# A change to a kernel

A Trainium2 kernel in raw Bass. Each change is traced through the code before it is run; then its result is given, and at the end why.

## The inputs

From the reference program:

~~~python
D_MODEL = 1024
BATCH = 1
SEQ = 512
DEPTH = 1
D_FF = 2816
RMS_EPS = 1e-6
N_DIR = 2
D_HYENA = 512
HYENA_ORDER = 2
HYENA_BANDS = 16
HYENA_EMB = 2 * HYENA_BANDS + 1
HYENA_FFN = 64
HYENA_MIN_DECAY = abs(math.log(1e-2)) / 1.5
HYENA_MAX_DECAY = abs(math.log(1e-2)) / 0.3
FILTER_EPS = 1e-6
D_RWKV = 512
RWKV_HEAD = 64
RWKV_HEADS = D_RWKV // RWKV_HEAD
DECAY_LORA = 64
AAA_LORA = 64
GATE_LORA = 160
GN_EPS = 64e-5
N_HY_IN = 3 * D_HYENA
N_RW_IN = 3 * D_RWKV + N_DIR * (DECAY_LORA + AAA_LORA) + GATE_LORA
N_GATE = 2 * D_MODEL
N_IN = N_HY_IN + N_RW_IN + N_GATE
DEPTH_2 = 2
N_A = DEPTH_2 // 2
N_B = DEPTH_2 - N_A
A_HEADS = 8
A_QK_DIM = D_MODEL // 2 // A_HEADS
A_V_DIM = D_MODEL // A_HEADS
A_QK_W = A_HEADS * A_QK_DIM
A_V_W = A_HEADS * A_V_DIM
A_IN_WIDTH = 2 * A_QK_W + A_V_W + 2 * A_HEADS + A_V_W
A_CHUNK = 128
B_HEADS = 8
B_Q_LORA = 384
B_KV_LORA = 256
B_NOPE = 128
B_ROPE = 64
B_V = 128
B_QBLOCK = 128
ROPE_THETA = 10000.0
D_FF_2 = 4 * D_MODEL
EPS = 1e-6
def setup_inputs(seed=0):
    out = dict(first_inputs(seed))
    for name, value in second_inputs(seed + 1).items():
        if name != "x":
            out[name + "_2"] = value
    return out
def setup_inputs(seed=0):
    import zlib
    import numpy as np
    out = dict(_drawn_inputs(seed))
    spreads = {}
    factors = {'rw_w2': 3.657,
     'rw_k_k': 5.124,
     'rw_k_a': 3.487,
     'rw_ln_w': 4.85,
     'rw_ln_b': 8.0,
     'ffn2_norm': 3.066,
     'norm_g_2': 3.071,
     'a_head_g_2': 8.0,
     'kv_ada_b_2': 3.66,
     'kv_norm_g_2': 8.0,
     'kv_latent_g_2': 8.0,
     'b_q_latent_g_2': 8.0}
    for name, (base, spread) in spreads.items():
        noise = np.random.default_rng([zlib.crc32(name.encode()), seed]).standard_normal(out[name].shape)
        drawn = base * np.exp(spread * noise) if base else spread * noise
        out[name] = __import__('jax').numpy.asarray(drawn.astype(out[name].dtype))
    for name, factor in factors.items():
        out[name] = (out[name] * factor).astype(out[name].dtype)
    return out
~~~

## The kernel

This version passes the check below. Parts that the changes do not touch are left out, as marked.

~~~python
import math
from contextlib import ExitStack
import numpy as np
import concourse.bass as bass
from concourse import mybir
F32 = mybir.dt.float32
F32R = mybir.dt.float32r
ACT = mybir.ActivationFunctionType
ALU = mybir.AluOpType
AX = mybir.AxisListType
P = 128
D = 1024
L = 512
DT = D // P
TT = L // P
D_FF = 2816
D_HY = 512
# ... lines 18 to 38 left out
NOPE = 128
ROPE = 64
# ... lines 41 to 59 left out
for _name, _rows, _ in VECTORS:
# ... lines 61 to 64 left out
ROW_TILES = -(-_at // P)
# ... lines 66 to 69 left out
        self.sem, self.n = sem, 0
# ... lines 71 to 84 left out
                def _(pool):
                    pool.sem_clear(range(first, last + 1))
# ... lines 87 to 92 left out
        sem = stack.enter_context(nc.semaphore(name))
# ... lines 94 to 96 left out
def opened(nc, stack, tag, n=MOST_SEMAPHORES):
    Semaphores.room(nc, n)
    sb = lambda name, shape: stack.enter_context(nc.sbuf_tensor(f"{tag}_{name}", shape, F32))
    pb = lambda name, shape: stack.enter_context(nc.psum_tensor(f"{tag}_{name}", shape, F32))
    sem = lambda name: Semaphores.take(nc, stack, f"{tag}_{name}")
    return sb, pb, sem
def keep_clock(nc, e, out, n):
    for _ in range(n):
# ... lines 105 to 112 left out
        sb, pb, sem = opened(nc, s, "init")
        rows = sb("rows", [P, ROW_TILES, P])
        xin = sb("xin", [P, TT, D])
        ps = pb("ps", [P, 8, L])
        rows_zero, rows_in, x_in, tables_in = sem("rows_zero"), sem("rows_in"), sem("x_in"), sem("tables_in")
        vec_t, vec_c, x_t, x_c = sem("vec_t"), sem("vec_c"), sem("x_t"), sem("x_c")
        block = s.enter_context(nc.Block())
# ... lines 120 to 136 left out
        for row, k, width, src in pieces:
# ... lines 138 to 142 left out
        def _(sp):
            xv = I["x"][0].rearrange("(t p) d -> p t d", p=P)
            sp.dma_start(e.ident[:, :], I["c_ident"]).then_inc(tables_in, 16)
            sp.dma_start(e.heads[:, :], I["c_heads"]).then_inc(tables_in, 16)
            for t in range(TT):
                sp.dma_start(xin[:, t, :], xv[:, t, :]).then_inc(x_in, 16)
            sp.wait_ge(rows_zero, 1)
            for row, k, width, src in split:
                sp.dma_start(rows[row % P:row % P + k, row // P, 0:width], src).then_inc(rows_in, 16)
        @block.vector
        def _(dve):
            nc.vector.memset(rows[:, :, :], 0.0).then_inc(rows_zero, 1)
            nc.vector.memset(e.ones[:, :], 1.0)
            nc.vector.memset(e.eps[:, :], EPS)
            for k in range(DT):
                dve.wait_ge(x_t, k + 1)
                nc.vector.tensor_copy(e.x[:, k, :], ps[:, k % 4, :]).then_inc(x_c, 1)
            dve.wait_ge(vec_t, 1)
            nc.vector.tensor_copy(e.cols[:, :], ps[:, 4, 0:ROW_TILES * P]).then_inc(vec_c, 1)
        @block.tensor
        def _(pe):
            pe.wait_ge(tables_in, 32)
            pe.wait_ge(x_in, 16 * TT)
            for k in range(DT):
                if k >= 4:
                    pe.wait_ge(x_c, k - 3)
                for t in range(TT):
                    last = nc.tensor.transpose(ps[:, k % 4, t * P:(t + 1) * P],
                                               xin[:, t, k * P:(k + 1) * P], e.ident[:, :])
                last.then_inc(x_t, 1)
            pe.wait_ge(rows_in, 16 * len(split))
            for r in range(ROW_TILES):
                last = nc.tensor.transpose(ps[:, 4, r * P:(r + 1) * P], rows[:, r, :], e.ident[:, :])
            last.then_inc(vec_t, 1)
def norm_programs(nc, e, sb, pb, sem, src, n, hi, lo, gain, shift=None, scale=None, root=None,
                  known=False, scratch=None, pair=None, tag="n"):
    N = SimpleParts()
    N.count = n
    sq = scratch if scratch is not None else sb(f"{tag}_sq", [P, 4, L])
    pair = pair if pair is not None else sb(f"{tag}_pair", [P, 2, L])
    t, rs = sq[:, 0:3, :], sq[:, 3, :] if root is None else root
    u, turn = (pair, 2) if shift is not None else (t, 3)
    g1 = sb(f"{tag}_g1", [P, n])
    ps = pb(f"{tag}_ps", [P, L])
    sq_ready, pair_ready, summed = sem(f"{tag}_sq"), sem(f"{tag}_pair"), sem(f"{tag}_summed")
    inv_ready, rs_ready, steps = sem(f"{tag}_inv"), sem(f"{tag}_rs"), sem(f"{tag}_steps")
# ... lines 189 to 266 left out
def cut_programs(nc, e, sb, pb, sem, src, n, hi, lo, scratch=None):
# ... lines 268 to 285 left out
    nothing = lambda eng: None
# ... lines 287 to 294 left out
        self.func, self.factor, self.gate, self.taps, self.parts, self.side = func, factor, gate, taps, parts, side
        self.feeds, self.of_tile, self.padded = None, {}, padded
class Norm:
    def __init__(self, src, n, gain, dst=None, work=None, kind="parts", shift=None, scale=None, gate=None,
                 onto=None, root=None, known=False, fed=None, grown=None):
        self.src, self.n, self.gain, self.dst, self.work, self.kind = src, n, gain, dst, work, kind
        self.shift, self.scale, self.gate, self.onto = shift, scale, gate, onto
# ... lines 302 to 305 left out
    def __init__(self, src, n, dst, fed=None):
        self.src, self.n, self.dst, self.fed, self.kind, self.shift = src, n, dst, fed, "parts", None
# ... lines 308 to 317 left out
def lay_out(steps, ahead=0):
    done, over, act_out, dve_out, uses, merged = (Count() for _ in range(6))
    squares, norms, pieces, grown_even, grown_odd, his, los_dve, los_pool = (Count() for _ in range(8))
    taps, saves, halves, sides, columns = (Count() for _ in range(5))
# ... lines 322 to 399 left out
    def __init__(self, steps, raw, n=2):
        self.steps, self.items, self.raw, self.n = steps, lay_out(steps, n), raw, n
# ... lines 402 to 406 left out
def dense_buffers(nc, stack, tag, raw=None):
    b = Kept()
    b.raw = ring_memory(nc, stack, tag) if raw is None else raw
    b.wh, b.wl = (stack.enter_context(nc.sbuf_tensor(f"{tag}_{n}", [P, 2, 2 * DT * P], F32R)) for n in ("wh", "wl"))
    b.f = stack.enter_context(nc.sbuf_tensor(f"{tag}_f", [P, 4, L], F32))
    b.sq = b.f[:, 0:3, :]
    b.root = stack.enter_context(nc.sbuf_tensor(f"{tag}_sd", [P, 2, P], F32))
    b.g = stack.enter_context(nc.sbuf_tensor(f"{tag}_g", [P, 4, DT], F32))
    return b
def dense(nc, e, tag, steps, buf, guest=None, ahead=None):
# ... lines 417 to 420 left out
        sb, pb, sem = opened(nc, s, tag, 40)
        raw, wh, wl, f, sq, sd = buf.raw, buf.wh, buf.wl, buf.f, buf.sq, buf.root
        ps, sums, rs = pb("ps", [P, 4, L]), pb("sums", [P, L]), pb("rs", [P, L])
# ... lines 424 to 427 left out
        squared, summed, rooted, inverted, spread = (sem("squared"), sem("summed"), sem("rooted"), sem("inverted"),
                                                     sem("spread"))
        pieces, grown_even, grown_odd = sem("pieces"), sem("grown_even"), sem("grown_odd")
        hi_out, lo_dve, lo_pool, saved, steps_done = (sem("hi_out"), sem("lo_dve"), sem("lo_pool"), sem("saved"),
                                                      sem("steps"))
# ... lines 433 to 441 left out
        block = s.enter_context(nc.Block())
# ... lines 443 to 477 left out
        def _(sp):
            if beside:
                beside.sync(sp, -1)
            for it in items[begun:]:
                st = it.gemm
                if it.n >= 2:
                    sp.wait_ge(lo_ready, it.n - 1)
                ks = slice(it.k0, it.k1)
                if it.pair:
                    wv = st.w.rearrange("(k p) (two n) -> p k two n", p=P, two=2)
                    for t in range(2):
                        sp.dma_start(slot(raw, it)[:, :, t * P:(t + 1) * P],
                                     wv[:, ks, t, it.gi * P:(it.gi + 1) * P]).then_inc(loaded[it.n % 2], 16)
                else:
                    sp.dma_start(slot(raw, it), weights_of(it)).then_inc(loaded[it.n % 2], 16)
                if beside:
                    beside.sync(sp, it.n)
# ... lines 495 to 948 left out
def normed(nc, e, src, n, x, gain, shift=None, scale=None, root=None, known=False, scratch=None, pair=None, tag="n"):
# ... lines 950 to 954 left out
        sb, pb, sem = opened(nc, s, tag)
        loaded = sem("loaded")
        block = s.enter_context(nc.Block())
        @block.sync
        def _(sp):
            for dst, src in pairs:
                sp.dma_start(dst, src).then_inc(loaded, 16)
            sp.wait_ge(loaded, 16 * len(pairs))
# ... lines 963 to 967 left out
    half = np.arange(P) // CH
# ... lines 969 to 1016 left out
        ps = pb("f_ps", [FILT, 2, L])
        loaded, spectra_in, tables_in = sem("f_loaded"), sem("f_spectra_in"), sem("f_tables_in")
        z_ready, y_ready, sin_ready, steps = sem("f_z"), sem("f_y"), sem("f_sin"), sem("f_steps")
# ... lines 1020 to 1083 left out
        sb, pb, sem = opened(nc, s, "hys")
# ... lines 1085 to 1087 left out
        sq, total = sb("sq", [P, 2, 2, D_HY]), sb("total", [P, 2, D_HY])
# ... lines 1089 to 1091 left out
        ps = pb("ps", [P, 2, D_HY])
# ... lines 1093 to 1096 left out
        added, summed = sem("added"), sem("summed")
        inv_ready, k_done, k_out = sem("inv_ready"), sem("k_done"), sem("k_out")
        even_out, steps, back_in = sem("even_out"), sem("steps"), sem("back_in")
        block = s.enter_context(nc.Block())
        @block.sync
        def _(sp):
            sp.wait_ge(k_done, N)
            for dst, src in back_tables:
                sp.dma_start(dst, src).then_inc(back_in, 16)
            sp.wait_ge(back_in, 16 * len(back_tables))
# ... lines 1107 to 1241 left out
def hyena_long_convs(nc, e, uc, z2, cos, sin, cosT, sinT, spec, rcol, ahead):
    HALF = D_HY // 2
    CT = HT // 2
    M = TT // 2
# ... lines 1246 to 1248 left out
    source, gate, result = (v, x1), (x1, x2), (x1, z2)
    with ExitStack() as s:
        sb, pb, sem = opened(nc, s, "hyl")
# ... lines 1252 to 1261 left out
        turned, zt_ready, f_done, even_out = sem("turned"), sem("zt_ready"), sem("f_done"), sem("even_out")
# ... lines 1263 to 1266 left out
        block = s.enter_context(nc.Block())
        @block.sync
        def _(sp):
            ahead.load(sp, arrived)
            ahead.arrive(sp, arrived)
        @block.tensor
        def _(pe):
            def turn(u):
                o, half = UNITS[u]
                if u >= 2:
                    pe.wait_ge(gated, CT * (u - 1))
                for b in range(2):
                    if u > 0:
                        pe.wait_ge(zt_ready, 2 * (u - 1) + b + 1)
                    for i in range(2):
                        at = i * 2 * P + b
                        for c in range(CT):
                            last = nc.tensor.transpose(pt[:, b, i * HALF + c * P:i * HALF + (c + 1) * P],
                                                       source[o][:, CT * half + c, at:at + 2 * P - 1:2], e.ident[:, :])
                    last.then_inc(turned, 1)
# ... lines 1287 to 1328 left out
        def _(act):
            def bias(u):
# ... lines 1331 to 1426 left out
    steps = [norm, Gemm(I["w_in"][:, 0:N_HY], DT, h, n, "copy", dst=u, parts=norm,
                        taps=(lambda j: uc[:, j, :], at("hy_conv_w", n), at("hy_conv_w", 0), at("hy_conv_w", 2 * n),
                              at("hy_conv_b", 0)))]
# ... lines 1430 to 1446 left out
        last = nc.vector.tensor_copy(pick[:, c, 2 * c:2 * c + 2], e.heads[:, 0:P:CH])
# ... lines 1448 to 1450 left out
def rwkv_features(nc, e, I, rkv, lora, lw, a, g, kk, bonus, grown, tables):
    r, k, v = rkv[:, 0:RT, :], rkv[:, RT:2 * RT, :], rkv[:, 2 * RT:3 * RT, :]
    us = lora
    WD, AD, GD = 0, 1, 2
    rest = N_RW - MU_ROWS * P
    with ExitStack() as s:
        sb, pb, sem = opened(nc, s, "rwf")
# ... lines 1458 to 1460 left out
        sq = sb("sq", [P, RT, L])
# ... lines 1462 to 1465 left out
        ps = pb("ps", [P, 4, L])
        pn = pb("pn", [P, RT, L])
        loaded, act_in, done, taken = sem("loaded"), sem("act_in"), sem("done"), sem("taken")
        kks_ready, sq_ready, n_done, n_root, steps = sem("kks"), sem("sq"), sem("n_done"), sem("n_root"), sem("steps")
        rk_ready, b_done, b_out = sem("rk"), sem("b_done"), sem("b_out")
        picked, spread_in, inv_ready, wide, kk_ready = sem("picked"), sem("spread_in"), sem("inv"), sem("wide"), sem("kk")
        tables_in = sem("tables_in")
        block = s.enter_context(nc.Block())
        @block.sync
        def _(sp):
            load_spread(sp, I, spread).then_inc(spread_in, 16)
            sp.dma_start(w2[:, :], I["rw_w2"].rearrange("d r c -> (d r) c")).then_inc(loaded, 16)
            sp.dma_start(a2[:, :], I["rw_a2"].rearrange("d r c -> (d r) c")).then_inc(loaded, 16)
            sp.dma_start(g2[:, :], I["rw_g2"][0:P, :]).then_inc(loaded, 16)
            sp.dma_start(g2b[:, :], I["rw_g2"][P:P + rest, :]).then_inc(loaded, 16)
            for dst, table in tables:
                sp.dma_start(dst, table).then_inc(tables_in, 16)
            sp.wait_ge(tables_in, 16 * len(tables))
# ... lines 1484 to 1486 left out
        def _(pe):
# ... lines 1488 to 1493 left out
            for n, (kind, d, c) in enumerate(jobs):
# ... lines 1495 to 1510 left out
                else:
                    wt, src = (w2, WD) if kind == "w" else (a2, AD)
# ... lines 1513 to 1522 left out
        def _(act):
            for c in range(RT):
                nc.scalar.activation(sq[:, c, :], k[:, c, :], ACT.Square, scale=col(e, "rw_k_k", c))\
                    .then_inc(sq_ready, 1)
            act.wait_ge(n_done, 1)
            nc.scalar.activation(nrm[:, :], pn[0:2 * RT, 0, :], ACT.Sqrt).then_inc(n_root, 1)
            nc.scalar.activation(us[:, WD, :], us[:, WD, :], ACT.Tanh).then_inc(act_in, 1)
            nc.scalar.activation(us[:, GD, :], us[:, GD, :], ACT.Sigmoid).then_inc(act_in, 1)
            nc.scalar.activation(us[0:rest, GD + 1, :], us[0:rest, GD + 1, :], ACT.Sigmoid).then_inc(act_in, 1)
            for n, (kind, d, c) in enumerate(jobs):
                act.wait_ge(done, n + 1)
                if kind == "g":
                    ins = nc.scalar.activation(g[:, c, :], ps[:, n % 4, :], ACT.Copy)
                else:
                    dst, bias = (lw, "rw_w0") if kind == "w" else (a, "rw_a0")
                    ins = nc.scalar.activation(dst[:, d, :, c, :], ps[:, n % 4, :].rearrange("p (q i) -> p q i", i=QL),
                                               ACT.Sigmoid, bias=col(e, bias, d * RT + c))
                ins.then_inc(taken, 1)
        @block.gpsimd
        def _(pool):
            for c in range(RT):
                nc.gpsimd.tensor_scalar(kks[:, c, :], k[:, c, :], col(e, "rw_k_k", c), None, ALU.mult)\
                    .then_inc(kks_ready, 1)
# ... lines 1546 to 1580 left out
QCH = QL // CH
# ... lines 1582 to 1585 left out
def rwkv_scan(nc, e, I, rkv, lw, a, kk, y, g, bonus, rest, reset, scan_mask, levels):
# ... lines 1587 to 1590 left out
    with ExitStack() as s:
        sb, pb, sem = opened(nc, s, "rws", 45)
# ... lines 1593 to 1602 left out
        bank = [pb(f"bank{i}", [P, RT * QCH, CH]) for i in range(4)]
# ... lines 1604 to 1606 left out
        logs_done, exps_done, kd_done, scaled, steps = (sem("logs_done"), sem("exps_done"), sem("kd_done"),
                                                        sem("scaled"), sem("steps"))
# ... lines 1609 to 1616 left out
        block = s.enter_context(nc.Block())
# ... lines 1618 to 1630 left out
        def _(pool):
            for u in range(U):
                d, n = units[u]
                au = a[:, d, n, :, :]
                if u > 0:
                    pool.wait_ge(scaled, u)
                for c in range(RT):
                    ins = nc.gpsimd.tensor_scalar(kd[:, c, :], au[:, c, :], col(e, "rw_k_a", c), col_at(rest, c),
                                                  ALU.mult, ALU.add)
                ins.then_inc(kd_done, 1)
                pool.wait_ge(kd_done, 3 * u + 1)
                nc.gpsimd.tensor_tensor(kd[:, :, :], kd[:, :, :], of_unit(k, u), ALU.mult).then_inc(kd_done, 1)
                nc.gpsimd.tensor_tensor(kka[:, :, :], of_unit(kk, u), au, ALU.mult).then_inc(kd_done, 1)
            for c in range(RT):
                pool.wait_ge(biased, c + 1)
                nc.gpsimd.tensor_tensor(bonus[:, c, :], bonus[:, c, :], g[:, c, :], ALU.mult)
        @block.tensor
        def _(pe):
# ... lines 1649 to 1719 left out
            def turned(u):
# ... lines 1721 to 1857 left out
        def _(dve):
# ... lines 1859 to 1876 left out
            def scale(u, part):
# ... lines 1878 to 1896 left out
            def begin(u, part):
                d = units[u][0]
                wide = [P, RT * QCH, CH]
# ... lines 1900 to 2016 left out
def rwkv_group_norm(nc, e, I, y, bonus, g, ahead):
    with ExitStack() as s:
        sb, pb, sem = opened(nc, s, "rwn")
        cen, sq, rs = sb("cen", [P, RT, L]), sb("sq", [P, RT, L]), sb("rs", [2 * RT, L])
        pick, spread = sb("pick", [P, RT, 2 * RT]), sb("spread", [2 * RT, 2 * RT, CH])
        ps, pv, wide = pb("ps", [P, 2, L]), pb("pv", [P, L]), pb("wide", [P, RT, L])
        m_done, cen_ready, sq_ready, v_done = sem("m_done"), sem("cen"), sem("sq"), sem("v_done")
        inv_ready, rs_ready, steps, arrived = sem("inv"), sem("rs_ready"), sem("steps"), sem("arrived")
        picked, spread_in, widened, weighted = sem("picked"), sem("spread_in"), sem("widened"), sem("weighted")
        block = s.enter_context(nc.Block())
        @block.sync
        def _(sp):
            load_spread(sp, I, spread).then_inc(spread_in, 16)
            ahead.load(sp, arrived)
            ahead.arrive(sp, arrived)
        @block.tensor
        def _(pe):
            for c in range(RT):
                if c >= 2:
                    pe.wait_ge(cen_ready, c - 1)
                nc.tensor.matmul(ps[:, c % 2, :], e.heads[:, :], y[:, c, :], start=True, stop=True).then_inc(m_done, 1)
            pe.wait_ge(picked, 2)
            for c in range(RT):
                pe.wait_ge(sq_ready, c + 1)
                last = nc.tensor.matmul(pv[0:2 * RT, :], pick[:, c, :], sq[:, c, :], start=c == 0, stop=c == RT - 1)
            last.then_inc(v_done, 1)
            keep_clock(nc, e, wide[:, RT - 1, :], 8)
            pe.wait_ge(spread_in, 16)
            pe.wait_ge(rs_ready, 1)
            for c in range(RT):
                nc.tensor.matmul(wide[:, c, :], spread[:, 2 * c:2 * c + 2, :], rs[:, :], start=True, stop=True)\
                    .then_inc(widened, 1)
        @block.scalar
        def _(act):
            for c in range(RT):
                act.wait_ge(cen_ready, c + 1)
                nc.scalar.activation(sq[:, c, :], cen[:, c, :], ACT.Square).then_inc(sq_ready, 1)
            act.wait_ge(inv_ready, 1)
            nc.scalar.activation(rs[:, :], rs[:, :], ACT.Sqrt).then_inc(rs_ready, 1)
# ... lines 2056 to 2081 left out
def rwkv_branch(nc, e, I, rkv, y):
    halves = lambda at: floats(e, at, 8).rearrange("p a n -> p (a n)")\
# ... lines 2084 to 2087 left out
        sb, _, _ = opened(nc, s, "rw", 0)
# ... lines 2089 to 2095 left out
def prepare_columns(nc, e):
    with ExitStack() as s:
        sb, pb, sem = opened(nc, s, "columns")
        summed = sem("summed")
        block = s.enter_context(nc.Block())
        n, mu = MU_ROWS + 1, COL["rw_mu"]
        @block.scalar
        def _(act):
            nc.scalar.activation(e.cond[:, :], e.cols[:, COL["c_2"]:COL["c_2"] + DT], ACT.Silu)
        @block.vector
        def _(dve):
            nc.vector.tensor_tensor(e.shift_keep[:, :], e.cols[:, mu:mu + n], e.cols[:, mu + n:mu + 2 * n],
                                    ALU.add).then_inc(summed, 1)
            dve.wait_ge(summed, 1)
            nc.vector.tensor_scalar(e.shift_keep[:, :], e.shift_keep[:, :], -1.0, 1.0, ALU.mult, ALU.add)
def mlstm_gates(nc, e, I, h, rows, ccol, cosr, sinr, beside, behind):
    H = A_HEADS
    def programs(sb, pb, sem, links):
# ... lines 2114 to 2117 left out
        ones, zeros, ig, f, af, m, F, M = (floats(e, at, 1)[0:H, 0, :] for at in (39, 0, 1, 2, 3, 4, 5, 6))
# ... lines 2119 to 2121 left out
        dve_done, turned, hi_ready, lo_ready = sem("g_dve_done"), sem("g_turned"), sem("g_hi_ready"), sem("g_lo_ready")
        r_ready, abs_ready, c_ready, steps = sem("g_r"), sem("g_abs"), sem("g_c"), sem("g_steps")
# ... lines 2124 to 2180 left out
        def dve(eng, at):
# ... lines 2182 to 2198 left out
            if at == first + 3:
# ... lines 2200 to 2205 left out
                nc.vector.tensor_scalar(rows[:, 0, :], M[:, :], -1.0, None, ALU.mult).then_inc(dve_done, 1)
# ... lines 2207 to 2212 left out
def mlstm_heads(nc, e, I, qk, v, rows, ccol, out, og, ahead):
    H, W = A_HEADS, P + 1
    group_of = {h: g for g, hs in enumerate(MH_GROUPS) for h in hs}
    left = [h for h in range(H) if h not in MH_TURNS.values()]
    with ExitStack() as s:
        sb, pb, sem = opened(nc, s, "mh", 34)
        sel, causal = sb("sel", [H, H, P]), sb("causal", [P, P])
        dT, pT = sb("dT", [P, 3, L]), sb("pT", [P, 3, L])
        negM, sq = sb("negM", [P, 2, L]), sb("sq", [P, P])
# ... lines 2222 to 2227 left out
        used, taken, squared, steps = sem("used"), sem("taken"), sem("squared"), sem("steps")
        floors, floors_out, ones_ready = sem("floors"), sem("floors_out"), sem("ones_ready")
        inv_ready, rs_ready, scaled, turned = sem("inv"), sem("rs_ready"), sem("scaled"), sem("turned")
        gated, arrived = sem("gated"), sem("arrived")
        block = s.enter_context(nc.Block())
# ... lines 2233 to 2236 left out
        def _(sp):
            sp.dma_start(sel[:, :, :], I["c_sel"].rearrange("k (h p) -> k h p", h=H)).then_inc(loaded, 16)
            sp.dma_start(causal[:, :], I["c_causal"]).then_inc(loaded, 16)
            ahead.load(sp, arrived)
            ahead.arrive(sp, arrived)
        @block.tensor
        def _(pe):
            def broadcast(h):
                if h > 0:
                    pe.wait_ge(rows_out, h)
                nc.tensor.matmul(pm[:, :], sel[:, h, :], rows[:, 0, :], start=True, stop=True).then_inc(rows_done, 1)
# ... lines 2248 to 2254 left out
            def turn(k):
                pe.wait_ge(scaled, k + 1)
                if k > 0:
                    pe.wait_ge(gated, k)
                for i in range(TT):
                    last = nc.tensor.transpose(pt[:, i * P:(i + 1) * P], outT[:, k, i, 0:P], e.ident[:, :])
                last.then_inc(turned, 1)
# ... lines 2262 to 2272 left out
            for n, (h, j) in enumerate(units):
# ... lines 2274 to 2280 left out
                if j == 0 and h >= 2:
                    pe.wait_ge(taken, h - 1)
# ... lines 2283 to 2290 left out
        def _(act):
            def take_rows(h):
# ... lines 2293 to 2295 left out
                nc.scalar.activation(negM[:, h % 2, :], pm[:, :], ACT.Copy).then_inc(rows_out, 1)
            def take_head(h):
                act.wait_ge(used, TT * (h + 1))
                nc.scalar.activation(outT[:, h, :, :].rearrange("p (b i) n -> p b i n", b=2), blocks_of(h), ACT.Copy)\
                    .then_inc(taken, 1)
            def squares(h):
                act.wait_ge(taken, h + 1)
                for i in range(TT):
                    if TT * h + i > 0:
                        act.wait_ge(squared, TT * h + i)
                    nc.scalar.activation(sq[:, :], outT[:, h, i, 0:P], ACT.Square, accum_out=mean[:, h, i:i + 1])\
                        .then_inc(squared, 1)
            def root(g):
# ... lines 2309 to 2311 left out
                nc.scalar.activation(part, part, ACT.Sqrt).then_inc(rs_ready, 1)
            act.wait_ge(floors, 1)
            nc.scalar.activation(fcol[:, :, :], pt[:, 0:TT * H].rearrange("p (t h) -> p t h", h=H), ACT.Copy)\
# ... lines 2315 to 2331 left out
        def _(dve):
# ... lines 2333 to 2335 left out
            def columns(h):
                d, m, c = outT[:, h, :, P], mag[:, h % 2, :], rs[:, h, :]
                dve.wait_ge(taken, h + 1)
# ... lines 2339 to 2341 left out
                dve.wait_ge(squared, TT * (h + 1))
# ... lines 2343 to 2345 left out
                if h == hs[-1]:
                    part = rs[:, hs[0]:h + 1, :]
                    nc.vector.reciprocal(part, part).then_inc(inv_ready, 1)
            def scale(k):
                dve.wait_ge(rs_ready, group_of[k] + 1)
                d = outT[:, k, :, 0:P]
                nc.vector.tensor_tensor(d, d, rs[:, k, :].unsqueeze(2).to_broadcast([P, TT, P]), ALU.mult)\
                    .then_inc(scaled, 1)
            def gate(k):
                dve.wait_ge(turned, k + 1)
# ... lines 2356 to 2369 left out
            for n, (h, j) in enumerate(units):
# ... lines 2371 to 2380 left out
                if waiting:
                    gate(waiting.pop())
                if (h, j) in MH_TURNS:
                    scale(MH_TURNS[h, j])
                    waiting.append(MH_TURNS[h, j])
            for k in waiting:
                gate(k)
            columns(H - 1)
            for k in left:
                scale(k)
            for k in left:
                gate(k)
        @block.gpsimd
        def _(pool):
            pool.wait_ge(loaded, 32)
            for n, (h, j) in enumerate(units):
                pool.wait_ge(p_ready, n + 1)
                diag = pT[:, n % 3, j * P:(j + 1) * P]
                nc.gpsimd.tensor_tensor(diag, diag, causal[:, :], ALU.mult).then_inc(p_masked, 1)
# ... lines 2400 to 2407 left out
        nc.tensor.matmul(ps, wh(k), xh(k), start=k == 0, stop=False)
        nc.tensor.matmul(ps, wh(k), xl(k), start=False, stop=False)
        last = nc.tensor.matmul(ps, wl(k), xh(k), start=False, stop=k == kt - 1)
    return last
def mla_keys_a(nc, e, I, hk, before, ckv, cosr, sinr, kr, raw_kv, split_kv):
    widths = (ROPE, P, P)
    with ExitStack() as s:
        sb, pb, sem = opened(nc, s, "ka", 34)
        raw = [sb(f"raw{j}", [P, DT, n]) for j, n in enumerate(widths)]
        wh, wl = ([s.enter_context(nc.sbuf_tensor(f"ka_{p}{j}", [P, DT, n], F32R)) for j, n in enumerate(widths)]
                  for p in ("wh", "wl"))
        t = floats(e, 35, 4)[0:32, :, :]
        ps = pb("ps", [P, 4, L])
        loaded = [sem(f"loaded{j}") for j in range(3)]
        kv_in = [sem("k_in"), sem("v_in")]
        hi_ready, lo_ready, done, steps = sem("hi_ready"), sem("lo_ready"), sem("done"), sem("steps")
# ... lines 2424 to 2428 left out
        def _(sp):
            w = I["kv_w_a_2"].rearrange("(k p) n -> p k n", p=P)
            for j, at in enumerate((KV_LORA, 0, P)):
                sp.dma_start(raw[j][:, :, :], w[:, :, at:at + widths[j]]).then_inc(loaded[j], 16)
            kv_b = I["kv_w_b_2"].rearrange("(k p) (h two n) -> p k h two n", p=P, h=B_HEADS, two=2)
            for i in range(2):
                for k in range(2):
                    sp.dma_start(raw_kv[i][:, k, :, :], kv_b[:, k, :, i, :]).then_inc(kv_in[i], 16)
        @block.tensor
        def _(pe):
            out = [ps[0:n, j, :] for j, n in enumerate(widths)]
            keep_clock(nc, e, ps[:, 3, :], 12)
            pe.wait_ge(hi_ready, 3)
            for k in range(DT):
                first.wait_part(pe, k)
                for j in range(3):
                    nc.tensor.matmul(out[j], wh[j][:, k, :], hk[0][:, k, :], start=k == 0, stop=False)
                    nc.tensor.matmul(out[j], wh[j][:, k, :], hk[1][:, k, :], start=False, stop=False)
            for j in range(3):
                pe.wait_ge(lo_ready, j + 1)
                for k in range(DT):
                    last = nc.tensor.matmul(out[j], wl[j][:, k, :], hk[0][:, k, :], start=False, stop=k == DT - 1)
                last.then_inc(done, 1)
        @block.scalar
        def _(act):
            for j in range(3):
                act.wait_ge(loaded[j], 16)
                nc.scalar.activation(wh[j][:, :, :], raw[j][:, :, :], ACT.Copy).then_inc(hi_ready, 1)
            first.act[0](act)
            for i in range(2):
                act.wait_ge(kv_in[i], 32)
                nc.scalar.activation(split_kv[i][0][:, :, :, :], raw_kv[i][:, :, :, :], ACT.Copy).then_inc(kv_hi, 1)
            for j in range(2):
                act.wait_ge(done, j + 2)
                nc.scalar.activation(ckv[:, j, :], ps[:, 1 + j, :], ACT.Copy)
# ... lines 2464 to 2483 left out
def mla_keys_queries(nc, e, I, cp, split_kv, kv_norm, qp, q_norm, cosr, sinr, kn, v, qn, qr):
    H, KT = B_HEADS, Q_LORA // P
# ... lines 2486 to 2488 left out
    with ExitStack() as s:
        sb, pb, sem = opened(nc, s, "kq", 44)
        raw = e.nc.alloc_sbuf_tensor_at("kq_raw", [P, KT, H, NOPE + ROPE], F32, offset=e.arena_at + 16 * L * 4)[:, :, :, :]
        wh, wl = (s.enter_context(nc.sbuf_tensor(f"kq_{n}", [P, KT, H, NOPE], F32R)) for n in ("wh", "wl"))
# ... lines 2493 to 2495 left out
        loaded, w_hi, w_lo, done, taken = sem("loaded"), sem("w_hi"), sem("w_lo"), sem("done"), sem("taken")
        turned, steps = sem("turned"), sem("steps")
        kvn, qnm = kv_norm(sb, pb, sem), q_norm(sb, pb, sem)
        block = s.enter_context(nc.Block())
        ropes_of = lambda k: raw[:, k, :, NOPE:NOPE + ROPE].rearrange("p h (two n) -> p two h n", two=2)
        @block.sync
        def _(sp):
            sp.dma_start(raw[:, :, :, :], I["b_w_q_b_2"][0].rearrange("(k p) (h n) -> p k h n", p=P, h=H))\
                .then_inc(loaded, 16)
        @block.gpsimd
        def _(pool):
            kvn.pool(pool)
            qnm.pool(pool)
        @block.tensor
        def _(pe):
            def bank_free(n):
                if n < 4:
                    return
                if KV <= n - 4 < KV + ROPES:
                    pe.wait_ge(turned, (n - 4 - KV) // 2 + 1)
                else:
                    pe.wait_ge(taken, n - 3 if n - 4 < KV else n - 3 - ROPES)
# ... lines 2518 to 2538 left out
            for n in range(KV, KV + ROPES):
                bank_free(n)
                g, half = (n - KV) // 2, (n - KV) % 2
                of = lambda w: (lambda k: w[:, k, half, 4 * g:4 * g + 4, :].rearrange("p h n -> p (h n)"))
                three_passes(nc, ps[:, n % 4, :], of(rh), of(rl), x(0), x(1), KT).then_inc(done, 1)
# ... lines 2544 to 2549 left out
        def _(act):
            def take(n, dst):
                act.wait_ge(done, n + 1)
                nc.scalar.activation(dst, ps[:, n % 4, :], ACT.Copy).then_inc(taken, 1)
# ... lines 2554 to 2557 left out
            for n in range(H):
# ... lines 2559 to 2561 left out
                if n < KT:
                    nc.scalar.activation(rh[:, n, :, :, :], ropes_of(n), ACT.Copy).then_inc(w_hi, 1)
                elif n < 2 * KT:
                    k = n - KT
                    nc.scalar.activation(wh[:, k, :, :], raw[:, k, :, 0:NOPE], ACT.Copy).then_inc(w_hi, 1)
# ... lines 2567 to 2572 left out
        def _(dve):
# ... lines 2574 to 2587 left out
            for g in range(2):
# ... lines 2589 to 2592 left out
                for i in range(4):
                    hp = slice(32 * i, 32 * i + 32)
                    ins = nc.vector.tensor_tensor(qr[0:32, 4 * g + i, :], t[hp, 0, :], t[hp, 1, :], ALU.subtract)
                    if i == 0:
                        ins.then_inc(turned, 1)
# ... lines 2598 to 2600 left out
                dve.wait_ge(turned, g + 1)
                dve.wait_ge(steps, st.n)
def mla_attention(nc, e, I, qn, qr, kn, kr, v, out, ahead):
    H = B_HEADS
    scale = (NOPE + ROPE) ** -0.5
    with ExitStack() as s:
# ... lines 2607 to 2612 left out
        p_normed, turned, pT_ready, used = sem("p_normed"), sem("turned"), sem("pT_ready"), sem("used")
# ... lines 2614 to 2618 left out
        def _(sp):
            sp.dma_start(mask[:, :], I["c_causal_row"]).then_inc(loaded, 16)
            ahead.load(sp, arrived)
            ahead.arrive(sp, arrived)
        @block.tensor
        def _(pe):
# ... lines 2625 to 2633 left out
            def turn(n):
                h, i = units[n]
                pe.wait_ge(p_normed, n + 1)
                if n >= 3:
                    pe.wait_ge(pT_ready, n - 2)
                for j in range(i + 1):
                    js = slice(j * P, (j + 1) * P)
                    last = nc.tensor.transpose(pt[:, n % 3, js], p[:, n % 3, js], e.ident[:, :])
                last.then_inc(turned, 1)
# ... lines 2643 to 2651 left out
            for n in range(N + 3):
                if n < N:
                    scores(n)
                if 2 <= n < N + 2:
                    turn(n - 2)
# ... lines 2657 to 2659 left out
        def _(dve):
# ... lines 2661 to 2663 left out
            def maximum(n):
# ... lines 2665 to 2667 left out
                diag = pS[:, b, i * P:(i + 1) * P]
                then(nc.vector.tensor_tensor(diag, diag, mask[:, :], ALU.add))
# ... lines 2670 to 2672 left out
                nc.vector.tensor_scalar(nm[:, b:b + 1], mx[:, b:b + 1], -scale, None, ALU.mult).then_inc(nm_ready, 1)
            def normalise(n):
# ... lines 2675 to 2677 left out
                then(nc.vector.reciprocal(inv[:, b:b + 1], total[:, b:b + 1]))
# ... lines 2679 to 2688 left out
        def _(act):
            def copies(n):
                h, i = units[n]
                act.wait_ge(turned, n + 1)
                if n >= 3:
                    act.wait_ge(used, n - 2)
                nc.scalar.activation(pT[:, n % 3, 0:(i + 1) * P], pt[:, n % 3, 0:(i + 1) * P], ACT.Copy)\
                    .then_inc(pT_ready, 1)
            def take_out(n):
                h, i = units[n]
                if i == TT - 1:
                    act.wait_ge(used, n + 1)
                    nc.scalar.activation(out[:, h, :], po[:, h % 2, :], ACT.Copy).then_inc(out_done, 1)
            for n in range(N):
# ... lines 2703 to 2705 left out
                if n >= 3:
                    act.wait_ge(turned, n - 2)
                nc.scalar.activation(p[:, b, 0:(i + 1) * P], pS[:, b, 0:(i + 1) * P], ACT.Exp, bias=nm[:, b:b + 1],
                                     scale=scale, accum_out=total[:, b:b + 1]).then_inc(p_ready, 1)
# ... lines 2710 to 2717 left out
def mla_mixer(nc, e, I, cosr, sinr, cq, y):
    H = B_HEADS
# ... lines 2720 to 2723 left out
    with ExitStack() as s2:
# ... lines 2725 to 2729 left out
        mla_keys_a(nc, e, I, hk, normed(nc, e, e.x, DT, hk, col_of("kv_norm_g_2"),
                                        shift=lambda k: e.kvada[:, k:k + 1],
                                        scale=lambda k: e.kvada[:, DT + k:DT + k + 1],
# ... lines 2733 to 2743 left out
def mlp_steps(e, I, l, y, h, fed, sides=(None, None)):
    part = lambda i: e.ada[:, l, i * DT:(i + 1) * DT]
    gain = lambda i: columns(e, "norm_g_2", DT, (4 * l + i) * DT)
    half = D_FF2 // P // 2
    ff, t = [tiles_of(e, 0, half), tiles_of(e, half, half)], floats(e, 0, DT)
    w1, w2 = I["mlp_w1_2"][l], I["mlp_w2_2"][l]
    cols = [slice(0, D_FF2 // 2), slice(D_FF2 // 2, D_FF2)]
    mixed = Norm(y, DT, gain(1), kind="onto", gate=part(2), onto=e.x[:, :, :], fed=fed)
    norm = Norm(e.x[:, :, :], DT, gain(2), dst=h, work=t, shift=part(3), scale=part(4), grown=mixed)
    up0 = Gemm(w1[:, cols[0]], DT, h, half, "sqrelu", dst=ff, parts=norm)
    down0 = Gemm(w2[cols[0], :], half, ff, DT, "copy", dst=y, parts=up0)
    up1 = Gemm(w1[:, cols[1]], DT, h, half, "sqrelu", dst=ff, side=sides[0])
# ... lines 2756 to 2789 stand in the diff
    with ExitStack() as s:
        e = Kept()
        e.side_in, e.side_loads = s.enter_context(nc.semaphore("side_in")), 0
        Semaphores.start(nc)
        keep = lambda name, shape: s.enter_context(nc.sbuf_tensor(name, shape, F32))
        e.x = keep("resid", [P, DT, L])
        e.ident, e.ones, e.heads = keep("ident", [P, P]), keep("ones", [P, P]), keep("heads", [P, P])
        e.cols, e.eps = keep("cols", [P, ROW_TILES * P]), keep("eps", [P, 1])
        load_constants(nc, e, I)
# ... lines 2799 to 2808 left out
        def side(w, at, n, dst, bias, cols=3 * P):
            return w[:, at * P:(at + n) * P], cols, e.cond, dst[:, at:at + n], bias[:, at:at + n]
# ... lines 2811 to 2830 left out
        H = A_HEADS
        qk, og = floats(e, 8, H), floats(e, 16, H)
        v, hh, y = padded_heads(e, 24), floats(e, 0, H), floats(e, 32, H)
        with ExitStack() as s2:
            h = two_parts(nc, s2, "h_mix", DT)
            gates = I["w_in"][:, N_HY + N_RW:N_HY + N_RW + 2 * D]
# ... lines 2837 to 2839 left out
            hy_gate = Gemm(gates[:, 0:D], DT, h, DT, "copy", dst=sig, func=ACT.Sigmoid)
            hy_out = Gemm(I["hy_out"], HT, zh, DT, "gate", dst=merged, gate=sig, parts=cut_z)
            rw_gate = Gemm(gates[:, D:2 * D], DT, h, DT, "copy", dst=sig, func=ACT.Sigmoid)
            rw_out = Gemm(I["rw_out"], RT, zr, DT, "merge", dst=merged, gate=sig, parts=cut_y)
# ... lines 2844 to 2849 left out
            norm = Norm(x, DT, columns(e, "norm_g_2", DT), dst=h, work=t, shift=e.ada[:, 0, 0:DT],
                        scale=e.ada[:, 0, DT:2 * DT], grown=final)
# ... lines 2852 to 2855 left out
            rows = floats(e, 42, 2)[0:H, :, :]
            ccol = e.root[:, 0:TT * H].rearrange("p (t h) -> p t h", h=H)
            cosr, sinr = floats(e, 40, 1)[:, 0, :], floats(e, 41, 1)[:, 0, :]
            along = mlstm_gates(nc, e, I, h, rows, ccol, cosr, sinr, ml_qk, down)
# ... lines 2860 to 2865 left out
            cut_h = Cut(hh, H, h)
            ml_out = Gemm(I["a_w_out_2"][0], H, h, DT, "copy", dst=y, parts=cut_h)
            mlp, last = mlp_steps(e, I, 0, y, h, ml_out, [ada(1, 32 + 8 * i, 8, 2 * P) for i in range(2)])
            norm = Norm(x, DT, columns(e, "norm_g_2", DT, 4 * DT), dst=h, work=t, shift=e.ada[:, 1, 0:DT],
                        scale=e.ada[:, 1, DT:2 * DT], grown=last, root=e.root[:, :])
            cq = floats(e, 32, Q_LORA // P)
            q_a = Gemm(I["b_w_q_a_2"][0], DT, h, Q_LORA // P, "copy", dst=cq, parts=norm)
            steps = [cut_h, ml_out] + mlp + [norm, q_a]
            with ExitStack() as s3:
                ahead = Ahead(steps, ring)
                mlstm_heads(nc, e, I, qk, v, rows, ccol, hh, og, ahead)
                dense(nc, e, "mlp0", steps, buf(s3, "mlp0", ahead.raw), ahead=ahead)
        attention = mla_mixer(nc, e, I, cosr, sinr, cq, y)
        with ExitStack() as s2:
# ... lines 2880 to 2891 stand in the diff
    from concourse.bass_utils import run_bass_kernel_spmd
    nc = bacc.Bacc("TRN2", target_bir_lowering=False, num_devices=1)
    arrays, aps = {}, {}
    for name, a in list(inputs.items()) + list(shape_tables().items()):
        a = np.ascontiguousarray(a)
        arrays[f"in_{name}"] = a
        aps[name] = nc.dram_tensor(f"in_{name}", a.shape, mybir.dt.from_np(a.dtype), kind="ExternalInput").ap()
    out = nc.dram_tensor("out_0", _OUT, F32, kind="ExternalOutput").ap()
    program(nc, aps, out)
    return run_bass_kernel_spmd(nc, [arrays], core_ids=[0]).results[0]["out_0"]
~~~

## The check

Each version is built for the chip and then run in the instruction-level simulator with its race detector on. The run must end, and the outputs must be finite and agree with the reference within bounds. A version can fail by a data race, a semaphore race, a deadlock, NaN or inf, wrong values, a read of memory that it has not written, or a refusal by the build. The simulator fills memory that was never written with NaN and refuses most reads of bytes that still belong to an earlier tile.

## Change 1, to the kernel above

~~~diff
--- before.py
+++ after.py
@@ -2756,34 +2756,87 @@
     down1 = Gemm(w2[cols[1], :], half, ff, DT, "add", dst=y, parts=up1, side=sides[1])
     after = Norm(y, DT, gain(3), kind="onto", gate=part(5), onto=e.x[:, :, :], fed=down1)
     return [mixed, norm, up0, down0, up1, down1, after], after
-def store_output(nc, e, out):
+def last_norm_and_store(nc, e, y, gate, gain, out):
     with ExitStack() as s:
         sb, pb, sem = opened(nc, s, "store")
-        rows = sb("rows", [P, TT, D])
-        ps = pb("ps", [P, 4, L])
-        turned, taken, stored = sem("turned"), sem("taken"), sem("stored")
+        g, diag, wide = sb("g", [P, DT]), sb("diag", [P, DT, P]), sb("wide", [P, D])
+        scaled, rows, sq = sb("scaled", [P, 2, D]), sb("rows", [P, TT, D]), sb("sq", [P, D])
+        ms, sd, r = sb("ms", [P, TT]), sb("sd", [P, TT]), sb("r", [P, TT])
+        py, px = pb("py", [P, 4, L]), pb("px", [P, 4, L])
+        g_ready, diag_ready, gain_done, gain_out = sem("g_ready"), sem("diag_ready"), sem("gain_done"), sem("gain_out")
+        y_turned, x_turned, squared, scaled_out = sem("y_turned"), sem("x_turned"), sem("squared"), sem("scaled_out")
+        rooted, inverted, summed, stored = sem("rooted"), sem("inverted"), sem("summed"), sem("stored")
         block = s.enter_context(nc.Block())
+        two = lambda banks, t: banks[:, 2 * (t % 2):2 * (t % 2) + 2, :]
+        halves = lambda of: of.rearrange("p (b n) -> p b n", b=2)
         @block.tensor
         def _(pe):
-            for n in range(2 * TT):
-                t, half = n // 2, n % 2
-                if n >= 4:
-                    pe.wait_ge(taken, n - 3)
-                for i in range(4):
-                    last = nc.tensor.transpose(ps[:, n % 4, i * P:(i + 1) * P],
-                                               e.x[:, 4 * half + i, t * P:(t + 1) * P], e.ident[:, :])
-                last.then_inc(turned, 1)
+            def turn(banks, src, t):
+                for k in range(DT):
+                    last = nc.tensor.transpose(banks[:, 2 * (t % 2) + k // 4, k % 4 * P:(k % 4 + 1) * P],
+                                               src[:, k, t * P:(t + 1) * P], e.ident[:, :])
+                return last
+            turn(py, y, 0).then_inc(y_turned, 1)
+            for k in range(DT):
+                pe.wait_ge(diag_ready, k + 1)
+                last = nc.tensor.matmul(px[:, 2 + k // 4, k % 4 * P:(k % 4 + 1) * P], e.ones[:, :], diag[:, k, :],
+                                        start=True, stop=True)
+            last.then_inc(gain_done, 1)
+            turn(py, y, 1).then_inc(y_turned, 1)
+            turn(px, e.x, 0).then_inc(x_turned, 1)
+            for t in range(1, TT):
+                if t + 1 < TT:
+                    pe.wait_ge(squared, t)
+                    pe.wait_ge(scaled_out, t)
+                    turn(py, y, t + 1).then_inc(y_turned, 1)
+                if t == 1:
+                    pe.wait_ge(gain_out, 2)
+                else:
+                    pe.wait_ge(summed, t - 1)
+                turn(px, e.x, t).then_inc(x_turned, 1)
         @block.scalar
         def _(act):
-            for n in range(2 * TT):
-                t, half = n // 2, n % 2
-                act.wait_ge(turned, n + 1)
-                nc.scalar.activation(rows[:, t, half * 512:(half + 1) * 512], ps[:, n % 4, :], ACT.Copy)\
-                    .then_inc(taken, 1)
+            act.wait_ge(g_ready, 1)
+            for k in range(DT):
+                nc.scalar.activation(diag[:, k, :], e.ident[:, :], ACT.Copy, scale=g[:, k:k + 1]).then_inc(diag_ready, 1)
+            act.wait_ge(gain_done, 1)
+            nc.scalar.activation(wide[:, 0:L], px[:, 2, :], ACT.Copy).then_inc(gain_out, 1)
+            for t in range(TT):
+                act.wait_ge(y_turned, t + 1)
+                if t > 0:
+                    act.wait_ge(squared, t)
+                nc.scalar.activation(halves(sq[:, :]), two(py, t), ACT.Square, accum_out=ms[:, t:t + 1])\
+                    .then_inc(squared, 1)
+                act.wait_ge(squared, t + 1)
+                nc.scalar.activation(sd[:, t:t + 1], ms[:, t:t + 1], ACT.Sqrt, bias=e.eps[:, 0:1], scale=1.0 / D)\
+                    .then_inc(rooted, 1)
+        @block.vector
+        def _(dve):
+            def scale(t):
+                dve.wait_ge(y_turned, t + 1)
+                if t >= 2:
+                    dve.wait_ge(summed, t - 1)
+                nc.vector.tensor_tensor(halves(scaled[:, t % 2, :]), two(py, t), halves(wide[:, :]), ALU.mult)\
+                    .then_inc(scaled_out, 1)
+            nc.vector.tensor_tensor(g[:, :], gate, gain, ALU.mult).then_inc(g_ready, 1)
+            dve.wait_ge(gain_done, 1)
+            nc.vector.tensor_copy(wide[:, L:D], px[:, 3, :]).then_inc(gain_out, 1)
+            dve.wait_ge(gain_out, 2)
+            scale(0)
+            for t in range(TT):
+                if t + 1 < TT:
+                    scale(t + 1)
+                dve.wait_ge(rooted, t + 1)
+                nc.vector.reciprocal(r[:, t:t + 1], sd[:, t:t + 1]).then_inc(inverted, 1)
+                dve.wait_ge(inverted, t + 1)
+                dve.wait_ge(scaled_out, t + 1)
+                dve.wait_ge(x_turned, t + 1)
+                nc.vector.scalar_tensor_tensor(halves(rows[:, t, :]), halves(scaled[:, t % 2, :]), r[:, t:t + 1],
+                                               two(px, t), ALU.mult, ALU.add).then_inc(summed, 1)
         @block.sync
         def _(sp):
             for t in range(TT):
-                sp.wait_ge(taken, 2 * t + 2)
+                sp.wait_ge(summed, t + 1)
                 sp.dma_start(out[0, t * P:(t + 1) * P, :], rows[:, t, :]).then_inc(stored, 16)
             sp.wait_ge(stored, 16 * TT)
 def program(nc, I, out):
@@ -2880,12 +2933,13 @@
             h = two_parts(nc, s2, "h_mla", DT)
             cut_h = Cut(y, B_HEADS, h)
             mla_out = Gemm(I["b_w_out_2"][0], B_HEADS, h, DT, "copy", dst=y, parts=cut_h)
-            mlp, _ = mlp_steps(e, I, 1, y, h, mla_out)
-            steps = [cut_h, mla_out] + mlp
+            mlp, after = mlp_steps(e, I, 1, y, h, mla_out)
+            mlp[-2].feeds = None
+            steps = [cut_h, mla_out] + mlp[:-1]
             ahead = Ahead(steps, ring_memory(nc, s2, "mlp1"))
             attention(ahead)
             dense(nc, e, "mlp1", steps, buf(s2, "mlp1", ahead.raw), ahead=ahead)
-        store_output(nc, e, out)
+        last_norm_and_store(nc, e, y, after.gate, after.gain, out)
 _OUT = (1, L, D)
 def kernel(**inputs):
     import concourse.bacc as bacc
~~~

### Trace

1. The diff, hunk by hunk.
- `store_output` becomes `last_norm_and_store`. SBUF: `g`, `diag`, `wide`, `scaled` (2 slots), `rows`, `sq`, `ms`, `sd`, `r`. PSUM: `py` and `px`, four banks each. Twelve semaphores.
- PE: transposes of `y` into `py`, a gain broadcast through `px` banks 2 and 3, transposes of `e.x` into `px`.
- ACT: `diag`, half of `wide`, squares and roots. DVE: `g`, the other half of `wide`, `scale(t)`, reciprocal, final sum.
- SP waits on `summed` instead of `taken`.
- `program`: the last Norm leaves `steps`, `mlp[-2].feeds = None`, and the new function gets `y`, `after.gate`, `after.gain`.

2. Space. PSUM: `py` is 4 × 512 × 4 = 8192 bytes, `px` the same, 16 KiB in all, exactly eight banks. SBUF: `diag` 4096, `wide` 4096, `scaled` 8192, `rows` 16384, `sq` 4096, plus 80 small bytes, about 36 KiB against 16 KiB before. The call stands after `s2` closes, and that scope held at least `wh` and `wl` (16 KiB each), `f` (8 KiB) and the parts `h`. The growth fits where those stood. Twelve semaphores are fewer than the 18 that `rwkv_features` takes under the same default.

3. The step list. `mlp` is `[mixed, norm, up0, down0, up1, down1, after]`, so `mlp[-2]` is `down1` and `mlp[:-1]` ends at it. A Gemm starts with `self.feeds, ... = None`, and the change restores that value. Can a dense list end in a Gemm? The `mlp0` list ends in `q_a`, so it can. Whether an "add" Gemm without a feed takes another path lies in lines left out. `e.x` still gets the `mixed` addition, since that stays in the list.

4. The formula. The removed step is `Norm(y, DT, gain(3), kind="onto", gate=part(5), onto=e.x)`. The new code forms `gate * gain`, multiplies `y`, divides by the root of mean square plus eps, and adds `e.x`. `self.shift, self.scale, self.gate, self.onto = shift, scale, gate, onto` keeps the gate under that name, and `gain` is kept too. `scale=1.0 / D` with an accumulation over 2 × 512 elements covers all 1024 features. `e.eps` is filled in `load_constants`. The values agree with the meaning of the arguments; the Norm body is left out.

5. Gain broadcast. ACT writes `diag[:, k, :]` as identity times `g[:, k]`, after `g_ready` 1. PE waits `diag_ready` k + 1 and computes ones.T @ diag, so column n of each row gets g[n, k], at feature k × 128 + n. The y transposes use the same layout: bank k // 4, columns (k % 4) × 128. Eight matmuls start their own groups, four per bank. Does a later start damage an earlier block? The Trainium skill's PSUM page says the flag clears written bits, not data; nothing accumulates across the blocks, so the values stand.

6. `wide`. ACT copies `px[:, 2, :]`, DVE copies `px[:, 3, :]`, both after `gain_done` 1, in different banks. Each increments `gain_out`; both waits ask for 2, the total, so no single engine's increment can stand for the other. DVE reads `wide` only after that wait.

7. PE reuse of `py`. Tiles 0 and 1 go to banks 0-1 and 2-3, untouched before. At loop t = 1, tile 2 enters banks 0-1 after `squared` 1 and `scaled_out` 1: both readers of tile 0 have completed. At t = 2, tile 3 enters banks 2-3 after both reach 2. At t = 3 there is none.

8. PE reuse of `px`. Tile 0 goes to banks 0-1, fresh. Tile 1 goes to banks 2-3 after `gain_out` 2. Tile 2 goes to banks 0-1 after `summed` 1, tile 3 to banks 2-3 after `summed` 2. Every overwrite follows its last read.

9. ACT and DVE on `py`. `Square` for tile 0 reads banks 0-1 after `y_turned` 1. `scale(0)` reads the same banks after `y_turned` 1 and `gain_out` 2. Does anything order these two? No semaphore does, and both may start right after the two `wide` copies. The PSUM page warns that on the chip two different engines on one bank and quadrant collide, two reads included. The bytes are not changed by either side, so no order between them can alter a value in a model that follows bytes. Whether the simulator's detector counts read beside read is not shown by any printed line. This stays the main open risk under B; it is not a write conflict.

10. ACT order. `sq` is rewritten for t only after `squared` t, the same semaphore that marks the previous write done. `ms[:, t]` is read after `squared` t + 1. `sd[:, t]` reaches DVE through `rooted` t + 1. Only ACT increments `squared` and `rooted`.

11. DVE order. `scaled` slot t % 2 is rewritten for t = 2 after `summed` 1 and for t = 3 after `summed` 2, and those sums were the slots' readers. `r[:, t]` is read after `inverted` t + 1, `scaled` after `scaled_out` t + 1, `px` after `x_turned` t + 1. All same-engine dependencies carry a wait.

12. Can it stall? DVE at t = 0 calls `scale(1)`, needing `y_turned` 2, which PE gives after the gain matmuls and without waiting on DVE sums. `rooted` 1 follows `squared` 1, and `x_turned` 1 is issued before the PE loop, so `summed` reaches 1. At t = 1 DVE needs `y_turned` 3, which asks only `squared` 1 and `scaled_out` 1; `x_turned` 2 asks `gain_out` 2. At t = 2 `scale(3)` needs `y_turned` 4, after `squared` 2 and `scaled_out` 2, and `x_turned` 3 needs `summed` 1. At t = 3 `x_turned` 4 needs `summed` 2. All counts exist before they are asked for; no cycle forms.

13. Operand rules. `scale` has one PSUM input and SBUF `wide`; the final `scalar_tensor_tensor` has SBUF `scaled`, a pointer scalar and one PSUM input. That meets the limit of one PSUM tensor input per VectorE instruction. Every operand starts at partition 0. The ACT `Copy` takes a `[P, 1]` scale; the ScalarE page allows per-partition scale pointers. Its `Square` reads two adjacent banks; the limit of one bank concerns matmul outputs.

14. Store. `rows[:, t, :]` leaves after `summed` t + 1, and four DMAs give 64, the value waited for. All 1024 columns of each row tile are written by the final sum before the read.

15. Weighing. No unordered write, missing count or illegal operand shows. The riskiest new access is the pair of simultaneous reads of `py` by ACT and DVE. Its overwrites are closed by `pe.wait_ge(squared, t)` with `pe.wait_ge(scaled_out, t)`, while the overlap of the reads themselves stays open. A smaller risk is the unfed "add" Gemm in unseen lines. The forecast is a pass, with a bank conflict as the likeliest failure.

Verdict before the run: it passes the check (chance of passing: 66 in 100).

### Result

The version failed with a data race.

~~~text
PsumBankConflict: PSUM bank conflict (core 0): DVE READ(store_py) and the earlier Activation READ(store_py) both use PSUM bank 0, partitions 0-31, and nothing orders them: the earlier instruction is Activation instruction #1061 and engine DVE is only synchronized with Activation instructions through #1060.
Prior Instruction I-24472 : ACT Activation wait:S[store_y_turned]>=1 out=[dt.float32@store_sq_set:[[1024, 128], [1, 1024]], dt.float32@store_ms_set:[[4, 128], [1, 1]]] in=[dt.float32@store_py_set:[[2048, 128], [1, 1024]], 0, 1, 0] func=ActivationFunctionType.Square  update:S[store_squared]++1
Current Instruction I-24497 : DVE TensorTensor wait:S[store_y_turned]>=1 out=[dt.float32@store_scaled_set:[[2048, 128], [1, 1024]]] in=[dt.float32@store_py_set:[[2048, 128], [1, 1024]], dt.float32@store_wide_set:[[1024, 128], [1, 1024]]] op=AluOpType.mult  update:S[store_scaled_out]++1
~~~

## Trying a fix

Step 9 found it: instruction #1061 is the `Square` for tile 0, and DVE is ordered with Activation only through #1060. `scale(t)` waits on `y_turned` alone, so every tile is exposed. A wait there for `squared` at t + 1 supplies the missing order and leaves ACT free.

~~~diff
--- before.py
+++ after.py
@@ -2815,4 +2815,5 @@
             def scale(t):
                 dve.wait_ge(y_turned, t + 1)
+                dve.wait_ge(squared, t + 1)
                 if t >= 2:
                     dve.wait_ge(summed, t - 1)
~~~

Each `scale(t)` now follows the `Square` of its own tile. `Square` for tile 2 or 3 already follows the `scale` two tiles back, through `scaled_out` and `y_turned`. Reaching `squared` t + 1 needs only `scaled_out` t - 1, which DVE has given by then, so no cycle forms. The two gain copies use separate `px` banks. What remains open is the output values, above all the unfed "add" Gemm in left-out lines. Chance of passing: 88 in 100.

The patched version passed the check.

The run confirms that ordering each `scale(t)` after its tile's `Square` clears the check; the patched version was not run on a chip. This cures the fault. It gives up the overlap of the two reads of one tile. ACT could instead wait on `scaled_out`. "`scale(t)` waits on `y_turned` alone" is too strong: for t of 2 or more it also waits on `summed`, and `scale(0)` comes after DVE's wait for `gain_out` 2, but none of these waits orders it after its own tile's `Square`. "needs only `scaled_out` t - 1" is false: ACT's `g_ready` wait and, for tile 3, PE's earlier wait for `gain_out` 2 also need DVE.

## Why change 1 failed

The rule is the message's own and that of the Trainium skill's PSUM page: two engines on the same bank and quadrant must be ordered, even when both only read. Before the change, ACT alone read the store's PSUM tile, and `pe.wait_ge(taken, n - 3)` ordered PE's rewrites after those reads.

A chip can be harmed: that page reports ScalarE reads beside VectorE reads raising `PSUM_COLLISION` on 20 of 20 executes of overlapping streams, mostly with wrong data. Overlap here is likely, since both reads start near each other (not run).

The trace in hindsight. Step 9 went wrong. It found the exact pair, noted "No semaphore does", and recalled that two reads collide on the chip, then set that aside: "no order between them can alter a value in a model that follows bytes". That assumed a checker that compares bytes only. The check fails a version for a data race, and the PSUM page says colliding readers mostly get wrong data, so harm needs no change to the stored bytes. The two waits on `y_turned`, set beside `two(py, t)` in both engines, were enough for a firm forecast of a failure.

Step 15 then graded an established unordered bank access as only the "riskiest new access" and forecast a pass. Its clause "No unordered write" was true but not the test that PSUM needs. The orderings of steps 7 and 8 hold on recount. The unfed "add" Gemm of steps 3 and 15 also stands in the patched version, so it was no fault to the check.

To carry over. When a change lets ScalarE and VectorE both read a PSUM tile as soon as TensorE finishes it, check that one read is ordered after the other's completion, directly or through other waits, because two engines' reads of one bank and quadrant, even of different bytes, conflict just as a write and a read do.
